# A change to a kernel

A Trainium2 kernel in Tile. Each change is traced through the code before it is run; then its result is given, and at the end why.

## The inputs

From the reference program:

~~~python
D_MODEL = 1024
BATCH = 1
SEQ = 1024
DEPTH = 1
N_MIXERS = 2
EPS = 1e-6
GLA_HEADS = 4
GLA_DK = D_MODEL // 2 // GLA_HEADS
GLA_DV = D_MODEL // GLA_HEADS
GLA_GATE_RANK = 16
GLA_GATE_TAU = 16.0
GLA_CHUNK = 64
GLA_IN = 2 * GLA_HEADS * GLA_DK + GLA_HEADS * GLA_DV + GLA_GATE_RANK + GLA_HEADS * GLA_DV
MLA_HEADS = 8
MLA_NOPE = 128
MLA_ROPE = 64
MLA_V = D_MODEL // MLA_HEADS
MLA_Q_LORA = D_MODEL // 4
MLA_KV_LORA = D_MODEL // 8
MLA_IN = MLA_Q_LORA + MLA_KV_LORA + MLA_ROPE
MLA_SCALE = (MLA_NOPE + MLA_ROPE) ** -0.5
ROPE_THETA = 10000.0
Q_BLOCK = 128
MOE_GROUPS = 8
MOE_PER_GROUP = 8
MOE_EXPERTS = MOE_GROUPS * MOE_PER_GROUP
MOE_TOPK = 2
MOE_FF = D_MODEL // 4
MOE_BLOCK = 128
CHUNK = 64
D_MIX = D_MODEL
SSD_WIDTH = D_MIX // 2
ATTN_WIDTH = D_MIX - SSD_WIDTH
SSD_HEAD_DIM = 64
SSD_HEADS = SSD_WIDTH // SSD_HEAD_DIM
SSD_GROUPS = 2
SSD_HPG = SSD_HEADS // SSD_GROUPS
SSD_STATE = 128
SSD_CONV = 4
SSD_CHUNK = CHUNK
ATTN_HEAD_DIM = 64
LEFT_CHUNKS = 8
def setup_inputs(seed=0):
    out = dict(first_inputs(seed))
    for name, value in second_inputs(seed + 1).items():
        if name != "x":
            out[name + "_2"] = value
    return out
def setup_inputs(seed=0):
    import zlib
    import numpy as np
    out = dict(_drawn_inputs(seed))
    spreads = {}
    factors = {'norm_mix_w_2': 2.916,
     'ssd_conv_b_2': 8.0,
     'd_skip_2': 23.2,
     'ssd_norm_w_2': 3.731,
     'rel_bias_2': 3.55,
     'norm_ffn_w_2': 2.987}
    for name, (base, spread) in spreads.items():
        noise = np.random.default_rng([zlib.crc32(name.encode()), seed]).standard_normal(out[name].shape)
        drawn = base * np.exp(spread * noise) if base else spread * noise
        out[name] = __import__('jax').numpy.asarray(drawn.astype(out[name].dtype))
    for name, factor in factors.items():
        out[name] = (out[name] * factor).astype(out[name].dtype)
    return out
~~~

## The kernel

This version passes the check below. Parts that the changes do not touch are left out, as marked.

~~~python
import itertools
from contextlib import ExitStack
import concourse.bass as bass
import concourse.tile as tile
from concourse import mybir
from concourse._compat import with_exitstack
F32 = mybir.dt.float32
F32R = mybir.dt.float32r
BF16 = mybir.dt.bfloat16
I32 = mybir.dt.int32
U32 = mybir.dt.uint32
ACT = mybir.ActivationFunctionType
ALU = mybir.AluOpType
AX = mybir.AxisListType
PSUM = bass.MemoryType.PSUM
DRAM = bass.MemoryType.DRAM
# ... lines 17 to 23 stand in the diff
    return bass.AP(tensor=ap.tensor, offset=ap.offset, ap=[[0, parts], [1, n]])
def interleave(main, *others):
    acc = [0.0] * len(others)
    live = [True] * len(others)
    for _ in main:
        for i, (g, rate) in enumerate(others):
            acc[i] += rate
            while live[i] and acc[i] >= 1.0:
                acc[i] -= 1.0
                try:
                    next(g)
                except StopIteration:
                    live[i] = False
    for i, (g, _) in enumerate(others):
        if live[i]:
            for _ in g:
                pass
def drain(g):
    for _ in g:
        pass
class Ring:
    def __init__(self, pool, bufs=1):
        self.pool, self.bufs, self.n = pool, bufs, {}
    def tile(self, shape, dt, name, tag=None, bufs=None):
        tag = tag or name
        b = bufs or self.bufs
        i = self.n.get(tag, 0)
        self.n[tag] = i + 1
        return self.pool.tile(shape, dt, name=name, tag=f"{tag}_{i % b}", bufs=1)
class Slots:
    N = 7
    def __init__(self, k):
        self.k = k
        self.of = list(range(self.N))
        for g in range(29):
            self.of += self.of[2 * g:2 * g + 2][::-1 if g in (1, 4, 7) else 1]
        self.early, self.rest = ExitStack(), ExitStack()
    def open_early(self):
        g = self.early.enter_context(self.k.tc.tile_pool(name="m_g", bufs=1, reuse_waits="tile"))
        self.xg = g.tile([128, D], F32, name="xg0")
        self.k.nc.gpsimd.memset(self.xg, 0.0)
        self.p0 = self.early.enter_context(self.k.tc.tile_pool(name="m_e", bufs=1, reuse_waits="tile"))
    def open_rest(self):
        self.ps = [self.rest.enter_context(self.k.tc.tile_pool(name=f"m_w{i}", bufs=1, side="right",
                                                               reuse_waits="tile")) for i in range(1, self.N)]
    def w13(self, i):
        return self.pool(i).tile([128, 8, 512], F32, name="w13", tag=f"w13_{i}", bufs=1)
    def w2(self, i):
        return self.pool(i).tile([128, 2, D], F32, name="w2", tag=f"w2_{i}", bufs=1)
    def pool(self, i):
        return self.ps[i - 1] if i else self.p0
class Kernel:
    def __init__(self, ctx, tc):
        self.tc, self.nc = tc, tc.nc
        self.const = ctx.enter_context(tc.tile_pool(name="const", bufs=1))
        self.dram = ctx.enter_context(tc.tile_pool(name="dram", bufs=1, space=DRAM))
        nc = self.nc
        c = self.const
        self.zero = c.tile([128, 128], F32, name="zero")
        nc.gpsimd.memset(self.zero, 0.0)
        self.ident = c.tile([128, 128], F32, name="ident")
        nc.gpsimd.affine_select(out=self.ident, in_=self.zero, pattern=[[-1, 128]],
                                compare_op=ALU.not_equal, fill=1.0, base=0, channel_multiplier=1)
        self.sm = Ring(ctx.enter_context(tc.tile_pool(name="sm", bufs=1)), 4)
        self.mhalf = c.tile([128, 1], F32, name="mhalf")
        nc.gpsimd.memset(self.mhalf, -0.5)
        self.one = c.tile([128, 1], F32, name="one")
        nc.gpsimd.memset(self.one, 1.0)
    def transpose(self, out, src):
        n = src.shape[0]
        self.nc.tensor.transpose(out, src, self.ident[0:n, 0:n])
    def hi_lo(self, hi, lo, src, lo_eng=None):
        nc = self.nc
        nc.scalar.copy(out=hi, in_=src)
        (lo_eng or nc.vector).tensor_tensor(out=lo, in0=src, in1=hi.bitcast(F32), op=ALU.subtract)
# ... lines 99 to 107 left out
def phase_gla(k, x, attn_norm, w_in, w_gate, b_gate, out_norm, w_o, ffn_norm, w_group, w_expert,
              cvec, w_ada, b_ada, x1_d, h2_d, mod_d, keep, slots, load_13, load_2):
    tc, nc = k.tc, k.nc
    V, S, G_ = nc.vector, nc.scalar, nc.gpsimd
# ... lines 112 to 114 left out
    with top:
# ... lines 116 to 190 left out
        def projV_tile(ws, vt, t):
            ps = pp.tile([128, 512], F32, name="pj", tag="pj")[:, 0:256]
            sl = slice(t * 128, t * 128 + 128)
            for kk in range(8):
                w = ws[kk // 4]
                cs = slice((kk % 4) * 256, (kk % 4) * 256 + 256)
# ... lines 197 to 201 left out
            S.copy(out=vt[:, t, :], in_=ps)
        v0 = hd.tile([128, NT, 256], F32, name="vt", tag="vt")
        wv0 = []
        def tile_in(t):
# ... lines 206 to 225 left out
            sl = slice(t * 128, (t + 1) * 128)
# ... lines 227 to 232 left out
            for _ in range(8):
# ... lines 234 to 237 left out
        def projT(w, evac):
            for half in range(2):
                ps = pp.tile([128, 512], F32, name="pj", tag="pj")
                sl = slice(half * 512, half * 512 + 512)
                for kk in range(8):
                    cs = slice(kk * 128, kk * 128 + 128)
# ... lines 244 to 250 left out
        def alr():
            w = hd.tile([128, 8, 2, 16], F32R, name="walr")
            k.hi_lo(w[:, :, 0, :], w[:, :, 1, :], walr_r)
            for half in range(2):
                ps = pp.tile([128, 512], F32, name="pj", tag="pj")[0:32, :]
                sl = slice(half * 512, half * 512 + 512)
# ... lines 257 to 260 left out
                S.copy(out=alrT[:, sl], in_=ps)
        heads = {}
        def along(h):
# ... lines 264 to 266 left out
            for half in range(2):
                sl = slice(half * 512, half * 512 + 512)
# ... lines 269 to 322 left out
        def core(h, s):
            st = heads[h]
            sl = slice(s * 128, s * 128 + 128)
            s0 = slice(s * 128, s * 128 + 64)
            s1 = slice(s * 128 + 64, s * 128 + 128)
# ... lines 328 to 336 left out
            S.copy(out=a[0:64, 64:128], in_=A[0:64, 128:192])
            if s < 7:
                ks = hd.tile([128, 128], F32, name="ks", tag="ks", bufs=2)
                S.copy(out=ks, in_=A[:, 192:320])
# ... lines 341 to 343 left out
            if s < 7:
                nc.tensor.matmul(dS, ks, vt[:, s, :], start=True, stop=True, skip_group_check=True)
            if s > 0:
                nc.tensor.matmul(o, st["e3"][:, sl], st["S"], start=True, stop=False, skip_group_check=True)
            nc.tensor.matmul(o, a, vt[:, s, :], start=(s == 0), stop=True, skip_group_check=True)
            yield
            if s < 7:
                Sn = hd.tile([128, 256], F32, name="S", tag="S", bufs=2)
# ... lines 352 to 354 left out
                    V.scalar_tensor_tensor(out=Sn, in0=st["S"], scalar=st["dec"][:, s:s + 1], in1=dS, op0=ALU.mult,
                                           op1=ALU.add)
# ... lines 357 to 370 left out
        def copy_to(dst):
            return lambda ps, sl: S.copy(out=dst[:, sl], in_=ps)
        def prep(h, wq):
# ... lines 374 to 384 left out
            for i, _ in enumerate(projT(wr0, copy_to(st["r"][:, 0, :]))):
# ... lines 386 to 389 left out
            for i, _ in enumerate(projT(wr1, copy_to(st["r"][:, 1, :]))):
# ... lines 391 to 438 left out
        for i, _ in enumerate(pipeline(tile_in, NT)):
# ... lines 440 to 447 left out
        for _ in prep(0, wq):
# ... lines 449 to 452 left out
        for h in range(1, 4):
# ... lines 454 to 465 left out
            for t in range(NT):
                for i, _ in enumerate(projV_tile(st["next"], st["v"], t)):
# ... lines 468 to 475 left out
        wo = [wq] + [whl.tile([128, 2, 1024], F32R, name="whl", tag="whl") for _ in range(2)]
# ... lines 477 to 485 left out
        def mm_o(t):
            ot = ohl.pop(t)
            for half in range(2):
                ps = pp.tile([128, 512], F32, name="pj", tag="pj")
                cs = slice(half * 512, half * 512 + 512)
# ... lines 491 to 497 left out
        for kk in range(1, 8):
# ... lines 499 to 505 left out
        for _ in range(8):
# ... lines 507 to 517 left out
        def tail(t):
            sl = slice(t * 128, t * 128 + 128)
# ... lines 520 to 538 left out
            S.copy(out=hT2[:, 0:4, :], in_=pss[0])
# ... lines 540 to 545 left out
            S.copy(out=route.L[:, t, :], in_=lg)
# ... lines 547 to 552 left out
        w0 = slots.w13(0), slots.w2(0)
        for t in range(NT):
            for i, _ in enumerate(first if t == 0 else mm_o(t)):
# ... lines 556 to 575 left out
        for _ in pend:
# ... lines 577 to 581 left out
class Router:
    def __init__(self, k, wop, bx, psum, keep):
        self.k, self.wop, self.bx, self.keep = k, wop, bx, keep
        nc = k.nc
        self.psum = psum
# ... lines 587 to 596 left out
        self.g8 = iota("g8", [8], [[GCAP, 8]])
# ... lines 598 to 600 left out
        nc.gpsimd.tensor_scalar(out=r, in0=r, scalar1=GCAP - 128.5, scalar2=65536.0, op0=ALU.is_gt, op1=ALU.mult)
# ... lines 602 to 612 left out
    def batch(self, t0, t1):
        k, nc, bx = self.k, self.k.nc, self.bx
        V = nc.vector
# ... lines 616 to 632 left out
        V.tensor_reduce(out=gm, in_=g, axis=AX.X, op=ALU.max)
        gd = new("gd", 8)
        V.tensor_tensor(out=gd, in0=g, in1=b8(gm), op=ALU.subtract)
# ... lines 636 to 642 left out
        V.tensor_tensor(out=el3, in0=self.L[:, t0:t1, 8:72].rearrange("p n (g j) -> p n g j", g=8),
                        in1=goh.unsqueeze(3).to_broadcast([128, n, 8, 8]), op=ALU.mult)
        el = new("el", 8)
        V.tensor_reduce(out=el, in_=el3.rearrange("p n g j -> p n j g"), axis=AX.X, op=ALU.add)
        em = new("em")
        V.tensor_reduce(out=em, in_=el, axis=AX.X, op=ALU.max)
        p = new("p", 8)
        V.tensor_tensor(out=p, in0=el, in1=b8(em), op=ALU.subtract)
# ... lines 651 to 653 left out
        V.tensor_reduce(out=gs, in_=gd, axis=AX.X, op=ALU.add)
        es = new("es")
        V.tensor_reduce(out=es, in_=p, axis=AX.X, op=ALU.add)
        V.reciprocal(out=es, in_=es)
        V.tensor_tensor(out=p, in0=p, in1=b8(es), op=ALU.mult)
        yield
        m = new("m12", 2)
        V.tensor_reduce(out=m[:, :, 0], in_=p, axis=AX.X, op=ALU.max)
        oh1 = first_max(p, m[:, :, 0], "a")
        yield
        V.scalar_tensor_tensor(out=p, in0=oh1, scalar=-4.0, in1=p, op0=ALU.mult, op1=ALU.add)
        V.tensor_reduce(out=m[:, :, 1], in_=p, axis=AX.X, op=ALU.max)
# ... lines 666 to 674 left out
        V.tensor_tensor(out=self.M[:, t0:t1, 0:64], in0=Ek[0], in1=Ek[1], op=ALU.add)
        yield
        ps = new("ps")
        V.tensor_tensor(out=ps, in0=m[:, :, 0], in1=m[:, :, 1], op=ALU.add)
        V.tensor_tensor(out=ps, in0=ps, in1=gs, op=ALU.mult)
        V.reciprocal(out=ps, in_=ps)
        V.tensor_tensor(out=F[:, :, 3:5], in0=m, in1=ps.unsqueeze(2).to_broadcast([128, n, 2]), op=ALU.mult)
# ... lines 682 to 698 left out
        V.tensor_tensor(out=g8, in0=rk[:, :, 64:72], in1=goh, op=ALU.mult)
        V.tensor_reduce(out=gr, in_=g8, axis=AX.X, op=ALU.add)
# ... lines 701 to 704 left out
        V.tensor_scalar(out=ov, in0=pos, scalar1=ECAP - 0.5, scalar2=4096.0, op0=ALU.is_gt, op1=ALU.mult)
        V.tensor_tensor(out=low, in0=low, in1=pos, op=ALU.add)
        V.tensor_tensor(out=F[:, :, 1:3], in0=low, in1=ov, op=ALU.add)
        gm = new("gm2")
        V.tensor_scalar(out=gm, in0=gr, scalar1=-128.0, scalar2=None, op0=ALU.add)
        rhs = new("rhs", 5, 8)
        V.tensor_tensor(out=rhs, in0=F.unsqueeze(3).to_broadcast([128, n, 5, 8]),
                        in1=goh.unsqueeze(2).to_broadcast([128, n, 5, 8]), op=ALU.mult)
        last = None
        for t in range(t0, t1 + 1):
# ... lines 715 to 721 left out
            for i, oh in enumerate(last or ()):
                nc.tensor.matmul(self.tbl[:, i * 40:i * 40 + 40], oh, rhs[:, t - 1 - t0].rearrange("p f g -> p (f g)"),
                                 start=(t == 1 and i == 0), stop=(t == NT and i == 1), skip_group_check=True)
# ... lines 725 to 729 left out
        V.tensor_tensor(out=goh, in0=goh, in1=self.g8.unsqueeze(1).to_broadcast([128, n, 8]), op=ALU.mult)
        V.tensor_reduce(out=gm, in_=goh, axis=AX.X, op=ALU.add)
        V.tensor_tensor(out=gm, in0=gm, in1=gr, op=ALU.add)
        far = new("far")
        V.tensor_scalar(out=far, in0=gr, scalar1=GCAP - 0.5, scalar2=4096.0, op0=ALU.is_gt, op1=ALU.mult)
        V.tensor_tensor(out=gm, in0=gm, in1=far, op=ALU.add)
        V.tensor_scalar(out=self.keep["slot"][:, t0:t1], in0=gm, scalar1=8.0 * GCAP, scalar2=None, op0=ALU.min)
    def finish(self):
        nc, bx, keep = self.k.nc, self.bx, self.keep
        V = nc.vector
# ... lines 740 to 743 left out
        V.tensor_scalar(out=keep["xr1"], in0=f, scalar1=2.0, scalar2=self.hoff, op0=ALU.mult, op1=ALU.add)
        for q in range(4):
            V.tensor_scalar(out=keep["cq"][:, q], in0=tab[:, :, 1:3, :], scalar1=-1.0 - 128.0 * q, scalar2=None,
                            op0=ALU.add)
        V.tensor_copy(keep["sg"], tab[:, :, 3:5, :])
    def count(self):
        nc, keep = self.k.nc, self.keep
        cnt = self.psum.tile([128, 72], F32, name="cnt", tag="rk")
        for t in range(NT):
            nc.tensor.matmul(cnt, self.ones, self.M[:, t, :], start=(t == 0), stop=(t == NT - 1))
        c = self.bx.tile([128, 72], F32, name="cntk", bufs=1)
        nc.scalar.copy(out=c, in_=cnt)
        nc.gpsimd.tensor_scalar(out=c[:, 0:64], in0=c[:, 0:64], scalar1=float(GCAP - ECAP), scalar2=None, op0=ALU.add)
        m = self.bx.tile([128, 1], F32, name="cntm")
        nc.vector.tensor_reduce(out=m, in_=c, axis=AX.X, op=ALU.max)
        nc.vector.tensor_copy(keep["most"], m)
def tok_rows(nc, pool, tok1, n, xrow, tag):
    e = pool.tile([128, n], F32, name="tble" + tag)
    nc.vector.tensor_scalar(out=e, in0=tok1, scalar1=0.5, scalar2=65536.0, op0=ALU.is_lt, op1=ALU.mult)
    nc.vector.scalar_tensor_tensor(out=e, in0=tok1, scalar=-1.0, in1=e, op0=ALU.add, op1=ALU.add)
    nc.vector.tensor_copy(xrow, e)
    return e
def make_keep(ctx, k):
    c = ctx.enter_context(k.tc.tile_pool(name="keep", bufs=1, side="right"))
    return dict(
        pos=c.tile([128, NT, 2], F32, name="pos"), gr=c.tile([128, NT], F32, name="gr"),
        F=c.tile([128, NT, 5], F32, name="F"), E=c.tile([128, NT, 2, 64], BF16, name="Eall"),
        sg=c.tile([128, 2, 2, 8], F32, name="sgate"), cq=c.tile([128, 4, 2, 2, 8], F32, name="cq"),
        most=c.tile([128, 1], I32, name="most"), xrow=c.tile([128, 8], I32, name="xrow"),
        xr1=c.tile([128, 8], I32, name="xr1"),
        slot=k.const.tile([128, NT], I32, name="slot"))
def expert_loads(k, w1, w3, w2):
    nc = k.nc
    def row(w, e):
        return w[e] if isinstance(e, int) else w[bass.ds(e, 1)].rearrange("o a b -> (o a) b")
    def load_13(e, w, parts=1):
        n = 8 // parts
        for k0 in range(0, 8, n):
            for c0, src in ((0, w1), (256, w3)):
                nc.sync.dma_start(out=w[:, k0:k0 + n, c0:c0 + 256],
                                  in_=row(src, e).rearrange("(p k) f -> p k f", k=8)[:, k0:k0 + n, :])
    def load_2(e, w):
        nc.sync.dma_start(out=w, in_=row(w2, e).rearrange("(p k) d -> p k d", k=2))
    return load_13, load_2
def phase_moe(k, h2_d, x1_d, y_d, keep, slots, load_13, load_2, w0):
    tc, nc = k.tc, k.nc
    V, S, G = nc.vector, nc.scalar, nc.gpsimd
    with ExitStack() as ctx:
        E = ctx.enter_context
        def pool(name, n, **kw):
            return Ring(E(tc.tile_pool(name=name, bufs=1, reuse_waits="tile", **kw)), n)
        slots.open_rest()
        sp = pool("m_s", 1)
        php = pool("m_ph", 1, space=PSUM)
        pyp = pool("m_py", 3, space=PSUM)
        ptp = pool("m_pt", 2, space=PSUM)
        phd = pool("m_phd", 1, space=PSUM)
        w13, w2 = {0: w0[0]}, {0: w0[1]}
        def get_13(*es):
            for e in es:
                w13[e] = slots.w13(slots.of[e])
                load_13(e, w13[e], 2 if e == 63 else 1)
        def get_2(*es):
            for e in es:
                w2[e] = slots.w2(slots.of[e])
                load_2(e, w2[e])
        get_13(1)
        get_2(1)
        i128 = sp.tile([128, 128], F32, name="mi128")
        G.iota(i128, pattern=[[1, 128]], base=0, channel_multiplier=0, allow_small_or_imprecise_dtypes=True)
        def at(rows):
            return bass.IndirectOffsetOnAxis(ap=rows.bitcast(U32), axis=0)
        def gather(dst, src, rows, n=T):
            G.indirect_dma_start(out=dst, out_offset=None, in_=src, in_offset=at(rows), bounds_check=n - 1,
                                 oob_is_err=False)
# ... lines 819 to 830 stand in the diff
            hid = sp.tile([128, 2, 128], F32, name="hid")
            V.tensor_tensor(out=hid[0:n].rearrange("s k p -> s p k"), in0=sg[0:n].rearrange("s (p k) -> s p k", k=2),
                            in1=h[0:n, 256:512].rearrange("s (p k) -> s p k", k=2), op=ALU.mult)
            return hid[0:n]
        def down_t(hid):
            n = hid.shape[0]
            ps = phd.tile([128, 2, 128], F32, name="mhd", tag="mhd")
            for j in range(2):
                k.transpose(ps[:, j, 0:n], hid[:, j, :])
            hT = sp.tile([128, 2, 128], F32, name="hidT")
            V.tensor_copy(hT[:, :, 0:n], ps[:, :, 0:n])
            return hT
        def down(hT, *ws):
            n = 64 * len(ws)
            y = sp.tile([128, D], F32, name="my")
            for half, copy in ((0, S.copy), (1, V.tensor_copy)):
                cs = slice(half * 512, half * 512 + 512)
                ps = pyp.tile([128, 512], F32, name="mpy", tag="mpy")
                for kk in range(2):
                    for c, w in enumerate(ws):
                        nc.tensor.matmul(ps[c * 64:c * 64 + 64, :], hT[:, kk, c * 64:c * 64 + 64], w[:, kk, cs],
                                         start=(kk == 0), stop=(kk == 1), skip_group_check=True)
                copy(y[0:n, cs], ps[0:n])
                yield y[0:n]
        NP = 32
        for e in (2, 4):
            get_13(e, e + 1)
            get_2(e, e + 1)
# ... lines 859 to 865 stand in the diff
            G.affine_select(out=tri, in_=ones, pattern=[[1, 128]], compare_op=ALU.is_gt, fill=0.0, base=0,
                            channel_multiplier=-1)
            ok = ov.tile([128, NT, 2], F32, name="ook")
            V.tensor_scalar(out=ok, in0=keep["pos"], scalar1=ECAP - 0.5, scalar2=None, op0=ALU.is_gt)
            far = ov.tile([128, NT], F32, name="ofar")
            V.tensor_scalar(out=far, in0=keep["gr"], scalar1=GCAP - 0.5, scalar2=None, op0=ALU.is_gt)
            V.tensor_tensor(out=ok, in0=ok, in1=far.unsqueeze(2).to_broadcast([128, NT, 2]), op=ALU.max)
            M = ov.tile([128, NT, 64], BF16, name="oM")
            j64 = sp.tile([128, 4, 64], F32, name="oj64", tag="hid")
            for t in range(NT):
                for c in range(2):
                    V.tensor_scalar(out=j64[:, c, :], in0=keep["E"][:, t, c, :], scalar1=ok[:, t, c:c + 1], scalar2=None,
                                    op0=ALU.mult)
                V.tensor_tensor(out=M[:, t, :], in0=j64[:, 0, :], in1=j64[:, 1, :], op=ALU.add)
            ps = pyp.tile([128, 512], F32, name="ocnt", tag="mpy")
            for t in range(NT):
                nc.tensor.matmul(ps[:, 0:64], ones, M[:, t, :], start=(t == 0), stop=(t == NT - 1))
            blk = ov.tile([128, 64], F32, name="oblk")
            bi = ov.tile([128, 64], I32, name="obi")
            V.tensor_scalar(out=bi, in0=ps[:, 0:64], scalar1=63.0, scalar2=None, op0=ALU.add)
            V.tensor_single_scalar(out=bi, in_=bi, scalar=6, op=ALU.logical_shift_right)
            V.tensor_copy(blk, bi)
            one = ov.tile([128, 64], F32, name="oone")
            V.memset(one, 1.0)
            cum = ov.tile([128, 64], F32, name="ocum")
            V.tensor_tensor_scan(out=cum, data0=one, data1=blk, initial=0.0, op0=ALU.mult, op1=ALU.add)
            base = one
            V.tensor_tensor(out=base, in0=cum, in1=blk, op=ALU.subtract)
            V.tensor_scalar(out=base, in0=base, scalar1=64.0, scalar2=None, op0=ALU.mult)
            i32 = ov.tile([128, NB], F32, name="oi32")
            G.iota(i32, pattern=[[1, NB]], base=0, channel_multiplier=0, allow_small_or_imprecise_dtypes=True)
            eb = ov.tile([128, NB], F32, name="oeb")
            for j in range(0, NB, 4):
                V.tensor_tensor(out=j64, in0=cum.unsqueeze(1).to_broadcast([128, 4, 64]),
                                in1=i32[:, j:j + 4].unsqueeze(2).to_broadcast([128, 4, 64]), op=ALU.is_le)
                V.tensor_reduce(out=eb[:, j:j + 4], in_=j64, axis=AX.X, op=ALU.add)
            ebi = ov.tile([128, NB], I32, name="oebi")
            V.tensor_scalar(out=ebi, in0=eb, scalar1=63.0, scalar2=None, op0=ALU.min)
            sl = ov.tile([128, NT, 2], F32, name="osl")
            for t in range(NT):
                ps = pyp.tile([128, 512], F32, name="ork", tag="mpy")
                for s_ in range(t):
                    nc.tensor.matmul(ps[:, 0:64], ones, M[:, s_, :], start=(s_ == 0), stop=False)
                nc.tensor.matmul(ps[:, 0:64], tri, M[:, t, :], start=(t == 0), stop=True)
                V.tensor_tensor(out=j64[:, 2, :], in0=ps[:, 0:64], in1=base, op=ALU.add)
                for c in range(2):
                    V.tensor_tensor(out=j64[:, c, :], in0=keep["E"][:, t, c, :], in1=j64[:, 2, :], op=ALU.mult)
                    V.tensor_reduce(out=sl[:, t, c:c + 1], in_=j64[:, c, :], axis=AX.X, op=ALU.add)
            V.tensor_tensor(out=sl, in0=sl, in1=ok, op=ALU.mult)
            si = ov.tile([128, 2, NT, 2], I32, name="osi")
            V.tensor_copy(si[:, 0], sl)
            V.tensor_single_scalar(out=si[:, 1], in_=si[:, 0], scalar=6, op=ALU.logical_shift_right)
            V.tensor_single_scalar(out=si[:, 0], in_=si[:, 0], scalar=63, op=ALU.bitwise_and)
            lo = ov.tile([128, NT, 2], F32, name="olo")
            hi = ov.tile([128, NT, 2], F32, name="ohi")
            V.tensor_copy(lo, si[:, 0])
            V.tensor_copy(hi, si[:, 1])
            tbl = php.tile([128, 512], F32, name="otbl", tag="mh")[:, 0:2 * NB]
            for c in range(2):
                for t in range(NT):
                    oh = sp.tile([128, 256], F32, name="ooh", tag="sg")[:, 0:128]
                    V.tensor_scalar(out=oh, in0=i128, scalar1=lo[:, t, c:c + 1], scalar2=None, op0=ALU.is_equal)
                    rhs = ov.tile([128, 2 * NB], F32, name="orhs")
                    V.tensor_scalar(out=rhs[:, 0:NB], in0=i32, scalar1=hi[:, t, c:c + 1], scalar2=ok[:, t, c:c + 1],
                                    op0=ALU.is_equal, op1=ALU.mult)
                    V.tensor_scalar(out=rhs[:, NB:2 * NB], in0=rhs[:, 0:NB], scalar1=keep["F"][:, t, 3 + c:4 + c],
                                    scalar2=None, op0=ALU.mult)
                    V.tensor_scalar(out=rhs[:, 0:NB], in0=rhs[:, 0:NB], scalar1=keep["F"][:, t, 0:1], scalar2=None,
                                    op0=ALU.mult)
                    nc.tensor.matmul(tbl, oh, rhs, start=(c == 0 and t == 0), stop=(c == 1 and t == NT - 1))
            og = ov.tile([128, 2 * NB], F32, name="ogate")
            V.tensor_copy(og, tbl)
            ox = ov.tile([128, NB], I32, name="oxrow")
            tok_rows(nc, ov, og[:, 0:NB], NB, ox, "o")
            wa, wb = slots.w13(6), slots.w2(6)
            x = ov.tile([64, D], F32, name="ox")
            V.memset(x, 0.0)
            for j in range(NB):
                e = nc.sync.value_load(ebi[0:1, j:j + 1], min_val=0, max_val=63)
# ... lines 945 to 958 stand in the diff
                scatter(x1_d, xa, ox[0:64, j:j + 1])
        yp = pool("m_y", 1)
        x0 = [slots.xg, yp.tile([128, D], F32, name="xg1")]
        x1 = [yp.tile([128, 512], F32, name=f"xh{i}") for i in range(2)]
        Y0, Y1 = yp.tile([128, D], F32, name="Y0"), yp.tile([128, 512], F32, name="Y1")
        N1 = GCAP - 128
        def gather_group(g):
            b = g % 2
            gather(x0[b], h2_d, keep["xrow"][:, g:g + 1])
            gather(x1[b][0:64 + N1], h2_d.rearrange("t (h c) -> (t h) c", h=2), keep["xr1"][0:64 + N1, g:g + 1], 2 * T)
        def write_group(g):
            r = g * GCAP
            S.dma_start(out=y_d[r:r + 128, :], in_=Y0)
            for half in range(2):
                S.dma_start(out=y_d[r + 128:r + GCAP, half * 512:half * 512 + 512], in_=Y1[half * 64:half * 64 + N1])
        def masks(p):
            g, q = divmod(p, 4)
            s = sp.tile([128, 2, 128], F32, name="Ms", bufs=2)
            w = sp.tile([128, 2, 128], F32, name="Mw")
            for i in range(2):
                c1, c2 = (keep["cq"][:, q, i, c, g:g + 1] for c in range(2))
                g1, g2 = (keep["sg"][:, i, c, g:g + 1] for c in range(2))
                a = sp.tile([128, 128], F32, name="Ma")
                V.tensor_scalar(out=a, in0=i128, scalar1=c1, scalar2=None, op0=ALU.is_equal)
                V.scalar_tensor_tensor(out=s[:, i, :], in0=i128, scalar=c2, in1=a, op0=ALU.is_equal, op1=ALU.add)
                V.tensor_scalar(out=w[:, i, :], in0=i128, scalar1=c2, scalar2=g2, op0=ALU.is_equal, op1=ALU.mult)
                V.scalar_tensor_tensor(out=w[:, i, :], in0=a, scalar=g1, in1=w[:, i, :], op0=ALU.mult, op1=ALU.add)
# ... lines 986 to 1003 stand in the diff
            k.transpose(ps[:, 0:128], w[:, 0, :])
            k.transpose(ps[:, 128:192], w[0:64, 1, :])
            wT = sp.tile([128, 192], F32, name="MwT", bufs=2)
            S.copy(out=wT, in_=ps)
            return wT
        def rows_out(p, wT, y):
            first = p % 4 == 0
            def into(out, ps, copy):
                if first:
                    copy(out, ps)
                else:
                    V.tensor_tensor(out=out, in0=ps, in1=out, op=ALU.add)
            for half in range(2):
                cs = slice(half * 512, half * 512 + 512)
                ps = pyp.tile([128, 512], F32, name="mpy", tag="mpy")
                nc.tensor.matmul(ps, wT[:, 0:128], y[:, cs], start=True, stop=True)
                into(Y0[:, cs], ps, (S.copy, V.tensor_copy)[half])
            ps = pyp.tile([128, 512], F32, name="mpy", tag="mpy")
            for half in range(2):
                nc.tensor.matmul(ps[half * 64:half * 64 + 64], wT[:, 128:192], y[:, half * 512:half * 512 + 512],
                                 start=True, stop=True, skip_group_check=True)
            into(Y1, ps, S.copy)
            if p % 4 == 3:
                write_group(p // 4)
        V.memset(x0[1], 0.0)
        for b in range(2):
            V.memset(x1[b], 0.0)
        gather_group(0)
        gather_group(1)
        S.activation(out=k.sm.tile([128, 1], F32, name="ready", bufs=1), in_=k.one, func=ACT.Silu)
        get_13(6)
        get_2(6)
        def pair(d, q):
            return d.pop(2 * q), d.pop(2 * q + 1)
        m = masks(0)
        wT, ys, hid = {}, {}, None
        for p in range(NP):
# ... lines 1041 to 1049 stand in the diff
                m = masks(p + 1)
            if p % 4 == 3 and p // 4 + 2 < 8:
                gather_group(p // 4 + 2)
            if p:
                d = down(hT, *pair(w2, p - 1))
                ys[p - 1] = next(d)
                if p == NP - 1:
                    hT = down_t(hid)
                drain(d)
                get_2(*(e for e in (2 * p + 5, 2 * p + 6) if e < 64))
        rows_out(NP - 2, wT.pop(NP - 2), ys.pop(NP - 2))
        y = list(down(hT, *pair(w2, NP - 1)))[-1]
        rows_out(NP - 1, wT.pop(NP - 1), y)
def pipeline(make, n, every=1, front=False):
    live, started, tick = [], 0, 0
    while started < n or live:
        new = started < n and tick % every == 0
        if new:
            live.append(make(started))
            started += 1
        for g in live[-1:] + live[:-1] if front and new else list(live):
            try:
                next(g)
            except StopIteration:
                live.remove(g)
        tick += 1
        yield
def phase_two(k, p, x1_d, y_d, slot, mod_d, xr_d, out):
    tc, nc = k.tc, k.nc
    V, S, G = nc.vector, nc.scalar, nc.gpsimd
    top = ExitStack()
    def pool(stack, name, n, side="left", **kw):
        return Ring(stack.enter_context(tc.tile_pool(name=name, bufs=1, side=side, reuse_waits="tile", **kw)), n)
    with top:
        sm = pool(top, "c_sm", 4)
        ck = pool(top, "c_k", 1, "right")
        raw = pool(top, "c_raw", 3, "right")
        mix = top.enter_context(ExitStack())
        x0s, h1s, sds = ExitStack(), ExitStack(), ExitStack()
        h_d = k.dram.tile([128, 8, T], F32, name="h_d")
        act_d = k.dram.tile([22 * 128, T], F32, name="act_d")
        with ExitStack() as mixer:
            yp = pool(top, "c_y", 1, "right")
            whp = pool(top, "c_whl", 1, "right")
            WH = whp.tile([128, 4, 2, 1024], F32R, name="whl2", tag="whl2")
            wn = itertools.count(2)
            rh = ExitStack()
            hp = pool(rh, "c_h", 1, "right")
            hT = hp.tile([128, 2, 8, T], F32R, name="hT2")
            halves = (slice(0, 512), slice(512, 1024))
            split_eng = [None]
            def wraw(src_ap, kn, r=None):
                r = raw.tile([128, 1024], F32, name="wraw2", tag="wraw2") if r is None else r
                nc.sync.dma_start(out=r.rearrange("p (k c) -> p k c", k=kn), in_=src_ap)
                return r
            def wtile(src_ap, kn):
                return wsplit2(wraw(src_ap, kn))
            def wsplit2(r):
                w = WH[:, next(wn) % 4]
                k.hi_lo(w[:, 0, :], w[:, 1, :], r, split_eng[0])
                return w
            w_in = p["w_in"]
            def wcols(c0, tile=wtile):
                return tile(w_in[:, c0:c0 + 128].rearrange("(k p) c -> p k c", p=128), 8)
            def wrows(c0, k0):
                return wtile(w_in[k0 * 128:(k0 + 4) * 128, c0:c0 + 256].rearrange("(k p) c -> p k c", p=128), 4)
            def wrows512(c0, k0, tile=wtile):
                return tile(w_in[k0 * 128:(k0 + 2) * 128, c0:c0 + 512].rearrange("(k p) c -> p k c", p=128), 2)
            def projT(pd, w, evac):
                for half in range(2):
                    ps = pd.tile([128, 512], F32, name="pj2", tag="pj2")
                    sl = slice(half * 512, half * 512 + 512)
                    for kk in range(8):
                        cs = slice(kk * 128, kk * 128 + 128)
# ... lines 1124 to 1131 left out
            with ExitStack() as att:
# ... lines 1133 to 1136 left out
                with ExitStack() as nrm:
# ... lines 1138 to 1146 left out
                    def row(t):
                        if t < NT:
                            G.indirect_dma_start(out=xs[t], out_offset=None, in_=y_d,
                                                 in_offset=bass.IndirectOffsetOnAxis(ap=slot[:, t:t + 1].bitcast(U32),
                                                                                     axis=0),
                                                 bounds_check=8 * GCAP, oob_is_err=False, compute_op=ALU.add)
                    def spread(i):
                        for half, copy in ((0, S.copy), (1, V.tensor_copy)):
                            cs = slice(half * 512, half * 512 + 512)
                            ps = ptr.tile([128, 512], F32, name="prow", tag="ptrn")
                            nc.tensor.matmul(ps, ones[0:1, :], rows[0:1, i, cs], start=True, stop=True)
                            copy(rows[:, i, cs], ps)
# ... lines 1159 to 1178 left out
                    def tile_norm(t):
# ... lines 1180 to 1200 left out
                        for cs in halves if t == 0 else (slice(0, D),):
# ... lines 1202 to 1208 left out
                        sl = slice(t * 128, t * 128 + 128)
                        for half in range(2):
# ... lines 1211 to 1214 left out
                            ks = slice(half * 4, half * 4 + 4)
# ... lines 1216 to 1220 left out
                        for kk in range(8):
                            w = wv[kk // 2]
                            cs = slice((kk % 2) * 512, (kk % 2) * 512 + 512)
# ... lines 1224 to 1229 left out
                        S.copy(out=v[:, t, :], in_=ps)
# ... lines 1231 to 1233 left out
                    for _ in range(2):
# ... lines 1235 to 1259 left out
                rev = bass.AP(tensor=R.tensor, offset=R.offset + 256, ap=[list(R.ap[0]), [-1, 256]])
# ... lines 1261 to 1270 left out
                def qk_proj(hp_, w0, box):
                    q = b1.tile([128, T], F32, name="q2", tag="q2")
                    kt = b1.tile([128, T], F32, name="k2", tag="k2")
                    def evq(ps, sl):
                        src = bass.AP(tensor=ps.tensor, offset=ps.offset + 127,
                                      ap=[list(ps.ap[0]), [128, 4], [-1, 128]])
# ... lines 1277 to 1283 left out
                    yield from projT(pd, wk, lambda ps, sl: S.copy(out=kt[:, sl], in_=ps))
                    box["qk"] = (q, kt, pair_bias(hp_))
                def attend(hp_, q, kt, bias):
                    def unit(i):
                        nk = min(i + 1, 5)
                        return nk, nk * 128, (i + 1 - nk) * 128, slice(i * 128, i * 128 + 128)
# ... lines 1290 to 1314 left out
                    def soft2(i, st):
                        n = unit(i)[1]
                        for sc, sume, _ in st:
                            V.reciprocal(out=sume, in_=sume)
                        for sc, sume, _ in st:
                            V.tensor_scalar(out=sc[:, 0:n], in0=sc[:, 0:n], scalar1=sume, scalar2=None, op0=ALU.mult)
                    def value(i, st, between):
# ... lines 1322 to 1324 left out
                        for g0 in range(0, m, 4):
# ... lines 1326 to 1330 left out
                            (V.tensor_copy if g0 == 4 else S.copy)(out=PT[:, g0:g0 + gn, :], in_=pt[:, 0:gn, :])
# ... lines 1332 to 1339 left out
                        for j in range(nk):
                            for e in range(2):
                                c0 = hp_ * 128 + e * 64
                                nc.tensor.matmul(po[64 * e:64 * e + 64, :], v[:, k0 // 128 + j, c0:c0 + 64],
                                                 PT[:, e * nk + j, :], start=(j == 0), stop=(j == nk - 1),
                                                 skip_group_check=True)
# ... lines 1346 to 1348 left out
                        src = bass.AP(tensor=po.tensor, offset=po.offset + 127, ap=[list(po.ap[0]), [-1, 128]])
# ... lines 1350 to 1368 left out
                def z_proj():
                    for c0 in (0, 256):
                        ws = box["wz"]
                        for t in range(NT):
# ... lines 1373 to 1375 left out
                            sl = slice(t * 128, t * 128 + 128)
                            for kk in range(8):
                                w = ws[kk // 4]
                                cs = slice((kk % 4) * 256, (kk % 4) * 256 + 256)
# ... lines 1380 to 1384 left out
                            S.copy(out=z[:, t, c0:c0 + 256], in_=ps)
# ... lines 1386 to 1415 left out
            xT = (pool(x0s, "c_x0", 1).tile([128, 8, 512], F32, name="xbcT0"), x1t)
# ... lines 1417 to 1436 left out
            with ExitStack() as cv:
# ... lines 1438 to 1456 left out
                for half in range(2):
                    ps = pd.tile([128, 512], F32, name="pj3", tag="pj2")[0:16, :]
                    sl = slice(half * 512, half * 512 + 512)
# ... lines 1460 to 1463 left out
                    S.copy(out=dT[:, sl], in_=ps)
                def conv_tile(c):
                    u = cp.tile([128, T + 3], F32, name="u4", tag="u4")
                    G.memset(u[:, 0:3], 0.0)
                    o = [xT[i][:, c, :] for i in range(2)]
                    def evac(ps, sl):
                        S.activation(out=o[sl.start // 512], in_=ps, func=ACT.Identity, scale=cw[:, 3, c:c + 1],
                                     bias=cb[:, c:c + 1])
                        S.copy(out=u[:, 3 + sl.start:3 + sl.stop], in_=ps)
# ... lines 1473 to 1512 left out
                for c in range(8):
# ... lines 1514 to 1526 left out
                    for i, _ in enumerate(projT(pd, w, ev)):
# ... lines 1528 to 1568 left out
            with sds as sd:
# ... lines 1570 to 1591 left out
                def tile_ssd(t):
                    nonlocal st
                    sl = slice(t * 128, t * 128 + 128)
                    hs4 = slice(t % 4 * 128, t % 4 * 128 + 128)
                    xh = xT[t // 4]
# ... lines 1597 to 1607 left out
                    S.copy(out=xs, in_=px.rearrange("p a b -> p (a b)"))
# ... lines 1609 to 1613 left out
                    S.copy(out=Bt, in_=pb[:, 0:2, :])
# ... lines 1615 to 1633 left out
                    py = p1.tile([128, 512], F32, name="py", tag="py")
                    for h in range(8):
                        hs = slice(h * 64, h * 64 + 64)
                        if h % 2 == 0:
                            nc.tensor.matmul(py[:, h * 64:h * 64 + 128], xh[:, h // 2, hs4], dskip[:, h // 2, :],
                                             start=True, stop=False, skip_group_check=True)
                        nc.tensor.matmul(py[:, hs], L[:, h, :], X[:, hs], start=False, stop=True, skip_group_check=True)
# ... lines 1641 to 1691 left out
                    for half in range(2):
# ... lines 1693 to 1696 left out
                        for j in range(4):
                            kk = half * 4 + j
                            hs = slice(kk * 128, kk * 128 + 128)
# ... lines 1700 to 1721 left out
                def up_half(n, half, ps):
                    c, b = order[n], n % 2
                    for kk in range(8):
                        cs = slice(kk * 128, kk * 128 + 128)
# ... lines 1726 to 1731 left out
                    S.copy(out=U[b][:, 2 + half * 512:514 + half * 512], in_=ps)
# ... lines 1733 to 1739 left out
                for i, _ in enumerate(pl):
# ... lines 1741 to 1774 left out
                    if i > 18:
                        for _ in range(2):
                            next(fill, None)
                drain(fill)
        with ExitStack() as ff:
# ... lines 1780 to 1871 left out
            def product(n):
# ... lines 1873 to 1877 left out
                for kk in range(4):
                    cs = slice(kk * 128, kk * 128 + 128)
                    nc.tensor.matmul(ps, w[:, 0, cs], hi[:, kk, :], start=(kk == 0 and q in (1, 6, 7, 5)), stop=False,
                                     skip_group_check=True)
                    nc.tensor.matmul(ps, w[:, 0, cs], lo[:, kk, :], start=False, stop=False, skip_group_check=True)
                    nc.tensor.matmul(ps, w[:, 1, cs], hi[:, kk, :], start=False, stop=(kk == 3), skip_group_check=True)
# ... lines 1884 to 1887 left out
            def post(n):
                j, q = n // 7 + 2, ORDER[n % 7]
                if q == 1:
                    S.copy(out=X1, in_=psum[j, "A"])
# ... lines 1892 to 1897 left out
                elif q == 2:
                    acts[j] = act_tile(j)
                    scale(acts[j][:, 0:512], psum[j, "A"], j)
                    S.copy(out=Ug[:, 2:514], in_=psum[j, "A"])
# ... lines 1902 to 1972 left out
            def take(q, n0, into, kk):
                for i in range(n0):
# ... lines 1975 to 2032 left out
            def dmm(i, t):
                q, kk = steps[i]
                a, w = parts[i]
                ps, ts = tiles4[q][t], slice(t * 128, t * 128 + 128)
                nc.tensor.matmul(ps, a[:, 0, ts], w[:, 0, :], start=(kk == 0 and q != 3), stop=False,
                                 skip_group_check=True)
                nc.tensor.matmul(ps, a[:, 0, ts], w[:, 1, :], start=False, stop=False, skip_group_check=True)
                nc.tensor.matmul(ps, a[:, 1, ts], w[:, 0, :], start=False, stop=(kk == 10), skip_group_check=True)
            def evac(q, u):
                if q == 2:
                    S.copy(out=XA[u], in_=tiles4[1][u])
                elif q == 7:
                    add(O11[u], tiles4[2][u], XA[u])
                elif q == 6:
                    S.copy(out=XB[u], in_=tiles4[7][u])
# ... lines 2048 to 2066 left out
            def normed(t, pair, ss, first=False):
# ... lines 2068 to 2071 left out
                for c in (1, 0):
                    if first and c == 0:
                        S.mul(out=pair[c], in_=pair[c], mul=s1)
                    else:
                        V.scalar_tensor_tensor(out=pair[c], in0=pair[c], scalar=s1, in1=fin[c], op0=ALU.mult,
                                               op1=ALU.mult)
                    nc.sync.dma_start(out=out[t * 128:(t + 1) * 128, halves[c]], in_=pair[c])
# ... lines 2079 to 2108 left out
            for n in range(NP):
                j, pos = n // 7 + 2, n % 7
                for _ in range(2):
# ... lines 2112 to 2114 left out
                if n == NP - 5:
# ... lines 2116 to 2118 left out
                    stage += [x[:, m, :] for x in [raw.tile([128, 2, 512], F32, name="wraw2", tag="wraw2")
                                                   for _ in range(3)] for m in range(2)]
# ... lines 2121 to 2155 left out
            for i, (q, kk) in enumerate(steps[:N - 4]):
# ... lines 2157 to 2194 left out
                if kk == 0 and q != 3:
                    tiles4[q] = [pu() for _ in range(4)]
# ... lines 2197 to 2233 left out
def two_blocks(ctx, tc: tile.TileContext, a, out):
# ... lines 2235 to 2242 left out
    y_d = d.tile([8 * GCAP + 1, D], F32, name="y_d")
    k.nc.sync.dma_start(out=y_d[8 * GCAP:8 * GCAP + 1, :].rearrange("o (a b) -> (o a) b", b=128), in_=k.zero[0:8, :])
# ... lines 2245 to 2255 left out
def kernel(**inputs):
# ... lines 2257 to 2263 left out
    for name in _INS + list(_TWO.values()):
# ... lines 2265 to 2275 left out
~~~

## The check

Each version is built for the chip and then run in the instruction-level simulator with its race detector on. The run must end, and the outputs must be finite and agree with the reference within bounds. A version can fail by a data race, a semaphore race, a deadlock, NaN or inf, wrong values, a read of memory that it has not written, or a refusal by the build. The simulator fills memory that was never written with NaN and refuses most reads of bytes that still belong to an earlier tile. Tile gives a tile its slot at its first write; tiles of one tag take their slots in the order in which the code first writes them, while other ready work may be reordered; a deadlock over slots is found when the kernel is built.

## Change 1, to the kernel above

~~~diff
--- before.py
+++ after.py
@@ -17,7 +17,7 @@
 EPS = 1e-6
 T = 1024
 GCAP = 168
-ECAP = 64
+ECAP = 56
 D = 1024
 NT = 8
 def bcast_rows(ap, n, parts=128):
@@ -819,12 +819,12 @@
         def scatter(dst, src, rows, n=T):
             G.indirect_dma_start(out=dst, out_offset=at(rows), in_=src, in_offset=None, bounds_check=n - 1,
                                  oob_is_err=False)
-        def hidden(xT, *ws):
+        def hidden(xT, n0, *ws):
             n = 64 * len(ws)
             h = php.tile([128, 512], F32, name="mh", tag="mh")
             for kk in range(8):
                 for c, w in enumerate(ws):
-                    nc.tensor.matmul(h[c * 64:c * 64 + 64, :], xT[:, kk, c * 64:c * 64 + 64], w[:, kk, :],
+                    nc.tensor.matmul(h[c * 64:c * 64 + n0, :], xT[:, kk, c * n0:c * n0 + n0], w[:, kk, :],
                                      start=(kk == 0), stop=(kk == 7), skip_group_check=True)
             sg = sp.tile([128, 256], F32, name="sg")
             S.activation(out=sg[0:n], in_=h[0:n, 0:256], func=ACT.Silu)
@@ -859,7 +859,7 @@
         most = nc.values_load(keep["most"][0:1, 0:1], min_val=0, max_val=4 * T)
         with tc.If(most > GCAP), ExitStack() as over:
             ov = Ring(over.enter_context(tc.tile_pool(name="m_ov", bufs=1)), 1)
-            NB = -(-(2 * T // 64 + 6 * (T // (GCAP + 1))) // 4) * 4 if (ECAP, GCAP) == (64, 168) else 96
+            NB = -(-int(2 * T / min(ECAP + 1, 64) + (8 - ECAP / 32) * (T // (GCAP + 1))) // 4) * 4
             ones = ov.tile([128, 128], BF16, name="oones")
             V.memset(ones, 1.0)
             tri = ov.tile([128, 128], BF16, name="otri")
@@ -945,14 +945,14 @@
                 load_13(e, wa)
                 load_2(e, wb)
                 gather(x, h2_d, ox[0:64, j:j + 1])
-                xT = sp.tile([128, 8, 128], F32, name="xT")
+                xT = sp.tile([128, 8, 64], F32, name="oxT", tag="xT")
                 for half in range(2):
                     ps = ptp.tile([128, 4, 128], F32, name="mtr", tag="mtr")
                     for i in range(4):
                         kk = half * 4 + i
                         k.transpose(ps[:, i, 0:64], x[:, kk * 128:(kk + 1) * 128])
-                    S.copy(out=xT[:, half * 4:half * 4 + 4, 0:64], in_=ps[:, :, 0:64])
-                y = list(down(down_t(hidden(xT, wa)), wb))[-1]
+                    S.copy(out=xT[:, half * 4:half * 4 + 4, :], in_=ps[:, :, 0:64])
+                y = list(down(down_t(hidden(xT, 64, wa)), wb))[-1]
                 xa = sp.tile([128, 8, 128], F32, name="oxa", tag="xT")[0:64].rearrange("p a b -> p (a b)")
                 gather(xa, x1_d, ox[0:64, j:j + 1])
                 V.scalar_tensor_tensor(out=xa, in0=y, scalar=og[0:64, NB + j:NB + j + 1], in1=xa, op0=ALU.mult, op1=ALU.add)
@@ -986,18 +986,18 @@
             return s, w
         def slots_in(p, s):
             a, b = x0[p // 4 % 2], x1[p // 4 % 2]
-            ps = [ptp.tile([128, 4, 128], F32, name="mtr", tag="mtr") for _ in range(2)]
-            xT = sp.tile([128, 8, 128], F32, name="xT")
-            for j in range(4):
-                cs = slice(j * 128, j * 128 + 128)
-                for half in range(2):
-                    nc.tensor.matmul(ps[half][:, j, :], a[:, half * 512 + j * 128:half * 512 + j * 128 + 128], s[:, 0, :],
-                                     start=True, stop=False, skip_group_check=True)
-                for half, r in ((0, slice(0, 64)), (1, slice(64, 128))):
-                    nc.tensor.matmul(ps[half][:, j, :], b[r, cs], s[r, 1, :], start=False, stop=True,
+            ps = [ptp.tile([128, 4, 2, ECAP], F32, name="mtr", tag="mtr") for _ in range(2)]
+            xT = sp.tile([128, 8, 2 * ECAP], F32, name="xT")
+            s = s.rearrange("p i (c n) -> p i c n", c=2)[:, :, :, 0:ECAP]
+            for kk in range(8):
+                nc.tensor.matmul(ps[kk // 4][:, kk % 4], a[:, kk * 128:kk * 128 + 128], s[:, 0], start=(kk % 4 == 0),
+                                 stop=False, skip_group_check=True)
+            for half, r in ((0, slice(0, 64)), (1, slice(64, 128))):
+                for j in range(4):
+                    nc.tensor.matmul(ps[half][:, j], b[r, j * 128:j * 128 + 128], s[r, 1], start=False, stop=(j == 3),
                                      skip_group_check=True)
-            for half in range(2):
-                S.copy(out=xT[:, half * 4:half * 4 + 4, :], in_=ps[half])
+                S.copy(out=xT[:, half * 4:half * 4 + 4, :].rearrange("p k s -> p (k s)"),
+                       in_=ps[half].rearrange("p k c n -> p (k c n)"))
             return xT
         def turned(w):
             ps = phd.tile([128, 192], F32, name="mwt", tag="mwt")
@@ -1041,9 +1041,9 @@
             if p:
                 hT = down_t(hid)
             xT = slots_in(p, m[0])
-            hid = hidden(xT, *pair(w13, p))
             if p > 1:
                 rows_out(p - 2, wT.pop(p - 2), ys.pop(p - 2))
+            hid = hidden(xT, ECAP, *pair(w13, p))
             wT[p] = turned(m[1])
             get_13(*(e for e in (2 * p + 7, 2 * p + 8) if e < 64))
             if p + 1 < NP:
~~~

### Trace

1. The diff, hunk by hunk.
- `ECAP` goes from 64 to 56. It is read in `Router.batch` (`ov`), `count` (`GCAP - ECAP`), the overflow block (`ok`, `NB`), `slots_in` and the main call of `hidden`.
- `hidden` gains `n0`: the matmul output is `h[c * 64:c * 64 + n0, :]` (pool `m_ph`, tag `mh`, one PSUM bank) and the lhsT slice of `xT` has pitch `n0`. `n = 64 * len(ws)` is kept.
- `NB` gets a formula, which sizes the `m_ov` tiles and `otbl`.
- The overflow body uses `oxT` [128,8,64] under tag `xT` and calls `hidden(xT, 64, wa)`.
- `slots_in`: `ps` becomes two tiles [128,4,2,56] (tag `mtr`), `xT` becomes [128,8,112], `s` is viewed as (c n), and the start/stop flags and loop order change.
- Main loop: `rows_out(p - 2, ...)` moves ahead of `hidden(xT, ECAP, ...)`.

2. ECAP uses. `count` adds 168 - 56 = 112 to each expert column before the max, so `most > GCAP` holds when an expert count exceeds 56 or a group count exceeds 168. The overflow block keeps pos > 55.5, and the router pushes such slots out by 4096. Positions 0..55 stay in the main path. The cutoffs agree.

3. NB. min(57, 64) = 57; 2048/57 = 35.93; 8 - 56/32 = 6.25; 1024 // 169 = 6, giving 37.5. The sum 73.43 truncates to 73 and rounds up to 76. With ECAP 64 the same formula gives 32 + 36 = 68, the old value. An expert needs at least 57 entries to open a block, and each further block needs 64 more, so the first term bounds capacity overflow. At most 6 groups can exceed 168. `2 * NB` = 152 columns fits `otbl`, and `range(0, NB, 4)` divides evenly. Growth of the `m_ov` tiles is a few hundred bytes per partition. This closes.

4. Overflow body. Is the `oxT` slice right? With one weight, c = 0, and `xT[:, kk, 0:64]` is all of `oxT`, written by the two `S.copy` calls over kk 0..7. Output rows 0..63 are all written and n = 64. Tag `xT` is sized to its largest tile, `oxa` at 4096 bytes, so no extra space is needed. This closes.

5. `slots_in`, shapes. One `ps` tile is 4 * 112 * 4 = 1792 bytes, within a 2 KiB bank. For kk = 0, `a[:, 0:128]` with `s[:, 0]` ([128,2,56], strides 64 and 1) writes columns 0..111. For kk = 3, columns 336..447. For kk = 7, `ps[1]` columns 336..447. `s` is [128,2,128], which splits as c = 2, n = 64, and 0:56 drops only slots 56..63. The copy flattens 4 * 112 on both sides. `xT` is fully written before `hidden` reads `c * 56` to `c * 56 + 56`. This closes.

6. `slots_in`, flags. Does `start=(kk % 4 == 0)` lose data? The Trainium skill (PSUM) says a `first_mm` matmul clears the bits of the whole bank over the written quadrants; M is 128, so all four. The matmuls at kk 1..3 find clear bits in their own columns and overwrite. Each then sets its bits, so the later `b` matmuls with start=False accumulate. No second start falls in the bank, so nothing is cleared midway. The two row tiles, `r` = 0:64 and 64:128, go to `ps[0]` and `ps[1]`, and two live tiles sit in different banks. The preceding `a` matmuls use all rows. The `S.copy` of each half depends on that half's last matmul. This closes.

7. Rows 104..127 of `b`: the gather covers 64 + 40 = 104 rows, and `V.memset(x1[b], 0.0)` wrote the rest before the first gather. These reads are written.

8. Moved `rows_out`. At p = 2 it pops `wT[0]` and `ys[0]`, set at p = 0 and p = 1. It still precedes `down` of pair 1, which rewrites `my`. `hidden` pops `w13` for 2p, 2p+1 and still precedes `get_13` of 2p+7, 2p+8. There is no new cycle over `my`, `MwT` or `mpy`.

9. `hidden` in the main loop, trip p = 0. `h` is a new `mh` tile. With n0 = 56, c = 0 writes `h[0:56, :]` and c = 1 writes `h[64:120, :]`. Next comes `S.activation(out=sg[0:n], in_=h[0:n, 0:256], func=ACT.Silu)` with n = 64 * 2 = 128. It reads rows 0..127. Who wrote rows 56..63 and 120..127 of this tile? `php.tile(...)` writes nothing, the function has no memset on `h`, and the sixteen matmuls leave those rows out.

10. Could the matmul write the rest of its quadrant? M = 56 touches quadrants 0 and 1. The Trainium skill (PSUM) states that on the inactive partitions of a written quadrant the bit is set and the data is untouched. So the bits do not make rows 56..63 contain values; they keep whatever an earlier owner of the bank left, or never-written memory.

11. Could the overflow block have filled them? `otbl` writes 128 rows of tag `mh`, but only inside `tc.If(most > GCAP)`, as another tile and over columns 0..151 only. Its `hidden` calls write rows 0..63 only. Even when taken, rows 120..127 of columns 152..255 in the later `h` have no writer of their own, and all sixteen rows would belong to an earlier tile. When it is not taken, the bank's last content comes from the earlier phase, whose PSUM lines are partly left out. Either case is a read of bytes that `h` never wrote.

12. Would the values matter if the read were let through? `V.tensor_tensor(out=hid[0:n]...)` multiplies `sg` by `h[0:n, 256:512]`, again with rows 56..63 and 120..127. `down_t` transposes all 128 columns, and `y` gets rows for those slots. `rows_out` contracts `wT[:, 0:128]` with `y` over 128 slots. No kept token has a slot there, so the weights are zero; finite leftovers vanish, but NaN times zero is NaN. So a harmless result would depend on stale finite data, which the check's simulator does not allow as a tile read.

13. Recurrence. Every p = 0..31 calls `hidden(xT, ECAP, ...)`. From p = 1 the same bank and tag return as a new tile with the same unwritten rows.

14. Weighing. Steps 2 to 8 close. Step 9 is certain on every schedule: the first `Silu` of the main loop reads sixteen PSUM rows that nothing wrote for this tile. The check refuses most reads of an earlier tile's bytes; if the bank rows were entirely fresh, it would be a read of memory that it has not written. The first is likelier, since the earlier phase used PSUM heavily. The forecast is a read of unwritten or stale memory.

Verdict before the run: it reads memory that it has not written, or goes out of bounds (chance of passing: 12 in 100).

### Result

The version read memory that it had not written, or went out of bounds.

~~~text
RuntimeError: Attempt to read data for psum tensor mh_9979 (id: 714) accessed memory that's potentially conflicting with
  - pj_4268 (line 52, id: 234)
~~~

## Trying a fix

Step 9 found it: `mh_9979` is the `h` of `hidden`, tag `mh`, and `pj_4268` an earlier phase's projection tile. With `n0` = 56, rows 56..63 and 120..127 have no writer. The repair must read only written rows and still give `down_t` finite rows.

~~~diff
--- before.py
+++ after.py
@@ -828,8 +828,13 @@
                                      start=(kk == 0), stop=(kk == 7), skip_group_check=True)
             sg = sp.tile([128, 256], F32, name="sg")
-            S.activation(out=sg[0:n], in_=h[0:n, 0:256], func=ACT.Silu)
             hid = sp.tile([128, 2, 128], F32, name="hid")
-            V.tensor_tensor(out=hid[0:n].rearrange("s k p -> s p k"), in0=sg[0:n].rearrange("s (p k) -> s p k", k=2),
-                            in1=h[0:n, 256:512].rearrange("s (p k) -> s p k", k=2), op=ALU.mult)
+            if n0 < 64:
+                V.memset(hid[0:n], 0.0)
+            for c in range(len(ws)):
+                r = slice(c * 64, c * 64 + n0)
+                S.activation(out=sg[r], in_=h[r, 0:256], func=ACT.Silu)
+                V.tensor_tensor(out=hid[r].rearrange("s k p -> s p k"),
+                                in0=sg[r].rearrange("s (p k) -> s p k", k=2),
+                                in1=h[r, 256:512].rearrange("s (p k) -> s p k", k=2), op=ALU.mult)
             return hid[0:n]
         def down_t(hid):
~~~

Both readers of `h` now cover rows 0..55 and 64..119, exactly the matmul outputs. The memset supplies zeros for the other sixteen rows of `hid`, so `down_t` and `rows_out` see finite data. Starts at partitions 0 and 64 keep quadrant alignment, and no tile grows. `hid` is still transposed before its slot is rewritten. The remaining risk is a hidden fault in the new `slots_in` flags or the overflow path. Chance of passing: 86 in 100.

The patched version passed the check.

The run confirms that reading only written rows of `h`, over zeroed rows of `hid`, removes the refusal; the patched version was not run on a chip. The patch removes the read of the unwritten rows itself and keeps the whole change. It gives up one `Silu` and one multiply per pair for two of each plus a memset. The `n0` = 64 path has no result of its own: nothing printed shows that the run entered the overflow block.

## Why change 1 failed

The deciding rule is the check's: most reads of bytes that still belong to an earlier tile are refused, and the `Silu` read of `h` is one of these. The Trainium skill's PSUM page adds that a matmul leaves the data on the inactive partitions of a written quadrant untouched.

Before the change each matmul of a pair wrote 64 rows, so the two together filled all 128 rows that `Silu` and the multiply read, slots 56 to 63 of each expert included.

On a chip the stale rows would be finite projection values, meeting zero weights in `rows_out`, so by the code likely only the checker objects; not run.

The trace in hindsight. Step 9 decided the case, and step 10 correctly ruled out the quadrant rule as a writer. Recounted: 112 added in `count`, `NB` = 76 and 1792 bytes per `ps` tile all hold. Step 11 left open whose bytes lay in the bank because lines were left out; the message settles it as a `pj` tile. Step 14 ranked the stale read before fresh memory, and the result agrees. The patched version keeps the code of `slots_in` and the moved `rows_out`, so the closings of steps 5 to 8 are borne out in the simulator. Steps 3 and 4 concern the block under `tc.If(most > GCAP)`, of which only the build is a result.

To carry over. When a change narrows the rows a matmul writes into a PSUM tile, recount the rows that each later reader takes from that tile. Rows kept only as padding need their own write where a later reader such as the `Silu` or the multiply still takes them, and a tile allocated anew on each trip loses an earlier trip's clearing.
